# A change to a kernel

A Trainium2 kernel in Tile for eight cores. Each change is traced through the code before it is run; then its result is given, and at the end why.

## The inputs

From the reference program:

~~~python
D_MODEL = 2048
BATCH = 1
SEQ = 256
DEPTH = 2
EPS = 1e-6
MLA_HEADS = 8
MLA_Q_RANK = 512
MLA_KV_RANK = 256
MLA_NOPE = 128
MLA_ROPE = 64
MLA_V = 128
MLA_OUT = MLA_HEADS * MLA_V
ROPE_BASE = 10000.0
Q_BLOCK = 128
SSD_HEADS = 8
SSD_HEAD_DIM = 64
SSD_GROUPS = 2
SSD_STATE = 128
SSD_CONV = 4
SSD_CHUNK = 128
SSD_INNER = SSD_HEADS * SSD_HEAD_DIM
SSD_CONV_DIM = SSD_INNER + 2 * SSD_GROUPS * SSD_STATE
GLA_HEADS = 4
GLA_HEAD_K = 64
GLA_HEAD_V = 128
GLA_GATE_RANK = 16
GLA_GATE_TAU = 16.0
GLA_CHUNK = 64
GLA_KD = GLA_HEADS * GLA_HEAD_K
GLA_VD = GLA_HEADS * GLA_HEAD_V
D_FF = 5632
FFN_CONV = 3
D_MIX = MLA_OUT + SSD_INNER + GLA_VD
IN_SIZES = (MLA_Q_RANK, MLA_KV_RANK, MLA_ROPE,
            SSD_INNER, SSD_CONV_DIM, SSD_HEADS,
            GLA_KD, GLA_KD, GLA_VD, GLA_GATE_RANK, GLA_VD)
D_IN = MLA_Q_RANK + MLA_KV_RANK + MLA_ROPE + SSD_INNER + SSD_CONV_DIM + SSD_HEADS + 2 * GLA_KD + 2 * GLA_VD + GLA_GATE_RANK
~~~

The reference program's inputs, by name, type and shape, before any split over the cores:

~~~text
x: bfloat16 [1, 256, 2048]
attn_norm: bfloat16 [2, 2048]
w_in: bfloat16 [2, 2048, 3928]
mla_q_norm: bfloat16 [2, 512]
mla_w_uq: bfloat16 [2, 512, 1536]
mla_kv_norm: bfloat16 [2, 256]
mla_w_ukv: bfloat16 [2, 256, 2048]
ssd_conv_w: bfloat16 [2, 4, 1024]
ssd_conv_b: bfloat16 [2, 1024]
ssd_dt_bias: bfloat16 [2, 8]
ssd_a_log: bfloat16 [2, 8]
ssd_d: bfloat16 [2, 8]
ssd_norm: bfloat16 [2, 512]
gla_w_gk: bfloat16 [2, 16, 256]
gla_b_gk: bfloat16 [2, 256]
gla_norm: bfloat16 [2, 128]
w_out: bfloat16 [2, 2048, 2048]
ffn_norm: bfloat16 [2, 2048]
ffn_w_gate: bfloat16 [2, 2048, 5632]
ffn_w_up: bfloat16 [2, 2048, 5632]
ffn_dw_w: bfloat16 [2, 3, 5632]
ffn_dw_b: bfloat16 [2, 5632]
ffn_w_down: bfloat16 [2, 5632, 2048]
final_norm: bfloat16 [2048]
~~~

## The kernel

This version passes the check below. Parts that the changes do not touch are left out, as marked.

~~~python
import numpy as np
import concourse.bass as bass
from concourse import mybir
BF = mybir.dt.bfloat16
F32 = mybir.dt.float32
H = mybir.dt.float16
ACTF = mybir.ActivationFunctionType
ALU = mybir.AluOpType
AXL = mybir.AxisListType
AX = ("core_a", "core_b", "hbm")
G8 = [list(range(8))]
NEG = -1.0e30
def input_shard_spec():
    return {
        "x": (None, None, AX),
        "attn_norm": (None, AX),
        "ffn_norm": (None, AX),
        "final_norm": (AX,),
        "mla_w_uq": (None, None, AX),
        "mla_w_ukv": (None, None, AX),
        "w_out": (None, None, AX),
        "ffn_w_gate": (None, None, AX),
# ... lines 23 to 27 left out
def _consts():
# ... lines 29 to 45 left out
    MN = np.concatenate([mn, np.zeros((128, 128), np.float32), mn], axis=1)
# ... lines 47 to 61 left out
def kernel(tc, ins, outs):
# ... lines 63 to 68 left out
    V, S, P, T, SP = nc.vector, nc.scalar, nc.gpsimd, nc.tensor, nc.sync
    pid = nc.partition_id()
    from contextlib import ExitStack
    with ExitStack() as es:
# ... lines 73 to 77 left out
        BIG = {"grow": "bigA", "YC": "bigA", "DS0": "bigA", "ob0": "bigA", "DS1": "bigB", "ob1": "bigB", "garg": "bigB"}
        es.enter_context(tc.manual_schedule())
        def wk(shape, dt, name, bufs=1):
            return kp.tile(shape, dt, name=name, tag=BIG.get(name, name), bufs=bufs)
        NB = {"b": 5, "p": 1, "s": 2}
        def ps(name, dt=F32, tag="b"):
            w = 512 if dt == F32 else 1024
            return psp.tile([128, w], dt, name=name, tag=tag, bufs=NB[tag])
        def mm(out, lhsT, rhs, start, stop):
            return T.matmul(out, lhsT=lhsT, rhs=rhs, start=start, stop=stop, skip_group_check=True)
        act = S.activation
        def warm(n):
            pz = ps("pz", tag="s")
            for i in range(n):
                mm(pz[:, 0:256], identb, onesb, True, True)
        xl = wk([128, 2, 256], BF, "xl")
        SP.dma_start(xl[:], ins["x"][0].rearrange("(t p) c -> p t c", p=128))
        CA = cpool.tile([128, can.shape[1]], BF, name="CA")
        S.dma_start(CA[:], ca_d[:, :])
        identb = CA[:, 0:128]
        onesb = CA[:, 128:384]
        ga0 = cpool.tile([128, 2], BF, name="ga0")
        S.dma_start(ga0[:], ins["attn_norm"][0, :].rearrange("(j p) -> p j", p=128), allow_slow_non_contiguous=True)
        PR = wk([13, 704], BF, "PR")
        PRa = cpool.tile([12, 128], BF, name="PRa")
        PRMa = cpool.tile([128, 12], F32, name="PRMa")
        PRMn = cpool.tile([128, 4], F32, name="PRMn")
        zero2 = cpool.tile([128, 256], F32, name="zero2")
        dmy = cpool.tile([128, 1], F32, name="dmy")
        wgk = cpool.tile([128, 2, 128], BF, name="wgk")
        grow = wk([1, 2, 832], BF, "grow")
        uqt = cpool.tile([128, 5, 256], BF, name="uqt")
        kvt = cpool.tile([128, 4, 256], BF, name="kvt")
        identh_t = cpool.tile([128, 128], H, name="identh")
        identh = identh_t[:]
        onesh_t = cpool.tile([128, 128], H, name="onesh")
        onesh = onesh_t[:]
        cols = cpool.tile([128, 4], F32, name="cols")
        c16, qsc, chalf = cols[:, 0:1], cols[:, 1:2], cols[:, 2:3]
        half4 = cpool.tile([128, 4], F32, name="half4")
        PRM = cpool.tile([128, 6, 13], F32, name="PRM")
        CB = cpool.tile([128, cbn.shape[1]], BF, name="CB")
        FI = CB[:, 0:128]
# ... lines 121 to 123 left out
        MN = CB[:, 512:896]
        RP = cpool.tile([128, 256], F32, name="RP")
        rope = RP[:]
        U = cpool.tile([128, 384], H, name="U")
        U2 = cpool.tile([128, 256], H, name="U2")
        mmask = cpool.tile([128, 2], BF, name="mmask")
        spr = cpool.tile([1, 3, 2], BF, name="spr")
        sp3 = cpool.tile([128, 3, 2], F32, name="sp3")
        ngr = cpool.tile([1, 2, 128], BF, name="ngr")
        NG = cpool.tile([128, 2, 128], H, name="NG")
        gcol = cpool.tile([128, 2], F32, name="gcol")
        dgk = cpool.tile([128, 2, 4, 128], BF, name="dgk")
        wd5 = cpool.tile([128, 2048], BF, name="wd5")
        fa5 = cpool.tile([128, 256], H, name="fa5")
        dsk = cpool.tile([128, 2, 64], BF, name="dsk")
        Acol = cpool.tile([128, 2], F32, name="Acol")
# ... lines 140 to 154 left out
        def params_load0():
            P.dma_start(grow[0:1, :, 0:512], ins["mla_q_norm"][:, :].unsqueeze(0))
            P.dma_start(grow[0:1, :, 512:768], ins["mla_kv_norm"][:, :].unsqueeze(0))
# ... lines 158 to 174 left out
        def params_load2():
            d = P.dma_start
            for i, nm in enumerate(["ssd_dt_bias", "ssd_a_log", "ssd_d"]):
                d(spr[0:1, i, :], ins[nm][:, bass.ds(pid, 1)].rearrange("l o -> (l o)").unsqueeze(0), allow_slow_non_contiguous=True)
            d(ngr[0:1, :, 0:64], ins["gla_norm"][:, bass.ds((pid % 2) * 64, 64)].unsqueeze(0))
            d(ngr[0:1, :, 64:128], ins["ssd_norm"][:, bass.ds(pid * 64, 64)].unsqueeze(0))
        def params_a():
            V.tensor_copy(identh, identb)
            pgc = ps("pgc", tag="s")
            tpid = T.partition_id()
            for l in range(2):
                mm(pgc[0:104, l:l + 1], grow[0:1, l, bass.ds(tpid * 104, 104)], onesb[0:1, 0:1], True, True)
            V.tensor_copy(gcol[0:104, :], pgc[0:104, 0:2])
        def params_b():
            psr = ps("psr", tag="s")
            mm(psr[:, 0:6], onesb[0:1, 0:128], spr[0:1, :, :].rearrange("o a b -> o (a b)"), True, True)
            V.tensor_copy(sp3[:].rearrange("p a b -> p (a b)"), psr[:, 0:6])
            ppa = ps("ppa", BF, tag="s")
            T.transpose(ppa[:, 0:12], PRa[0:12, :], identb[0:12, 0:12])
            V.tensor_copy(PRMa[:], ppa[:, 0:12])
            V.tensor_scalar(PRMn[:, 0:2], PRMa[:, 10:12], 0.5, None, op0=ALU.mult)
            V.tensor_scalar(PRMn[:, 2:4], PRMa[:, 8:10], -1.0, None, op0=ALU.mult)
            for k in range(4):
                V.tensor_scalar(dgk[:, 0, k, :], identb, PRMa[:, k:k + 1], None, op0=ALU.mult)
        def params_c():
            ppr = ps("ppr", BF, tag="s")
            for m in range(6):
                n = 128 if m < 5 else 64
                T.transpose(ppr[0:n, 14 * m:14 * m + 13], PR[0:13, 128 * m:128 * m + n], identb[0:13, 0:13])
            pv6 = ppr[:, 0:84].rearrange("p (m c) -> p m c", c=14)
            V.tensor_copy(PRM[:, 0:5, :], pv6[:, 0:5, 0:13])
            V.tensor_copy(PRM[0:64, 5, :], pv6[0:64, 5, 0:13])
            for l in range(2):
                V.tensor_scalar(dsk[64:128, l, :], identb[64:128, 64:128], sp3[64:128, 2, l:l + 1], None, op0=ALU.mult)
        def params_d():
            for k in range(4):
                V.tensor_scalar(dgk[:, 1, k, :], identb, PRMa[:, 4 + k:5 + k], None, op0=ALU.mult)
        def params_n():
            png = ps("png", tag="s")
            mm(png[:, 0:256], onesb[0:1, 0:128], ngr[0:1, :, :].rearrange("o a b -> o (a b)"), True, True)
            V.tensor_copy(NG[:].rearrange("p a b -> p (a b)"), png[:, 0:256])
        def params_u():
            V.tensor_copy(U[:, 0:128], m01)
            V.memset(U[:, 128:384], 1.0)
            for h in range(2):
                V.tensor_copy(U2[:, 128 * h:128 * h + 128], m01)
        hold_on = [None]
        def hold(inst):
            hold_on[0] = inst
        def ld(out, in_, **kw):
            d = SP.dma_start(out, in_, **kw)
            if hold_on[0] is not None:
                tc.add_manual_dep(d.ins, hold_on[0].ins.name, mybir.DependencyInfo(mybir.DependencyClass.Sync, mybir.DependencyReason.DATA), reason="loads stand back for an exchange")
                hold_on[0] = None
        def emit(gen, n=None):
            k = 0
            while n is None or k < n:
                if next(gen, None) is None:
                    return
                k += 1
        def load_mla(l):
            uq, kv = uqt, kvt
            for h in range(2):
                SP.dma_start(uq[0:104, 2 * h:2 * h + 2, 0:192], ins["mla_w_uq"][l, 208 * h:208 * h + 208, :].rearrange("(s p) n -> p s n", p=104))
            SP.dma_start(uq[0:96, 4, 0:192], ins["mla_w_uq"][l, 416:512, :])
            SP.dma_start(kv[96:104, 0, :], ins["mla_w_ukv"][l, 0:8, :])
            SP.dma_start(kv[0:104, 1:3, :], ins["mla_w_ukv"][l, 8:216, :].rearrange("(s p) n -> p s n", p=104))
            SP.dma_start(kv[0:40, 3, :], ins["mla_w_ukv"][l, 216:256, :])
            return uq, kv
        def alloc_win():
            return (wpool.tile([128, 2, 8, 512], BF, name="w1", tag="w1", bufs=1),
                    wpool.tile([128, 2, 8, 129], BF, name="w2", tag="w2", bufs=1))
        def load_win(l, w1, w2, names, j):
            wi = ins["w_in"]
            segs = {
                "3": [(w1, 384, pid * 104, 104), (w1, 488, 3400, 16)],
                "v": [(w2, 0, pid * 64 + 2888, 64), (w2, 64, (pid + 1 - (pid % 2) * 2) * 64 + 2888, 64), (w2, 128, pid + 2368, 1)],
                "2": [(w1, 256, pid * 64 + 1856, 64), (w1, 320, pid * 64 + 1344, 64)],
                "0": [(w1, 0, (pid // 2) * 64 + 2376, 64), (w1, 64, (pid // 2) * 64 + 2632, 64)],
                "1": [(w1, 128, pid * 64 + 3416, 64), (w1, 192, pid * 64 + 832, 64)],
            }
            for nm in names:
                for (wt, o, c0, n) in segs[nm]:
                    cols = slice(c0, c0 + n) if isinstance(c0, int) else bass.ds(c0, n)
                    ld(wt[:, j, :, o:o + n], wi[l, :, cols].rearrange("(r j p) n -> j p r n", j=2, p=128)[j], allow_slow_non_contiguous=n == 1)
        def load_wout(l):
            wo = wpool.tile([128, 16, 256], BF, name="wo", tag="wo", bufs=1)
            src = ins["w_out"]
            for h in range(2):
                SP.dma_start(wo[0:64, 4 * h:4 * h + 4, :], src[l, 1536 + 256 * h:1792 + 256 * h, :].rearrange("(r p) n -> p r n", p=64))
                SP.dma_start(wo[64:128, 4 * h:4 * h + 4, :], src[l, 1024 + 256 * h:1280 + 256 * h, :].rearrange("(r p) n -> p r n", p=64))
            for h in range(4):
                SP.dma_start(wo[:, 8 + 2 * h:10 + 2 * h, :], src[l, 256 * h:256 * h + 256, :].rearrange("(r p) n -> p r n", p=128))
            return wo
        def mla_rot():
            V.tensor_scalar(uqt[0:104, :, 192:224], uqt[0:104, :, 160:192], -1.0, None, op0=ALU.mult)
            V.tensor_copy(uqt[0:104, :, 224:256], uqt[0:104, :, 128:160])
        def alloc_gu():
            return [wpool.tile([128, 4, 1408], BF, name="gu%d" % q, tag="gu%d" % q, bufs=1) for q in range(4)]
        def load_gu(l, gu, q):
            for r in range(4 * (q % 2), 4 * (q % 2) + 4):
                j = q // 2
                k0 = 256 * r + 128 * j
                gt = gu[q]
                for h in range(2):
                    ld(gt[:, r % 4, 352 * h:352 * h + 352], ins["ffn_w_gate"][l, k0:k0 + 128, 352 * h:352 * h + 352])
                    yield 1
                for h in range(2):
                    ld(gt[:, r % 4, 768 + 320 * h:1088 + 320 * h], ins["ffn_w_up"][l, k0:k0 + 128, 320 * h:320 * h + 320])
                    yield 1
                if r % 4 == 3:
                    h = r // 4
                    ld(gt[:, :, 704:768], ins["ffn_w_up"][l, 1024 * h:1024 * h + 1024, 640:704].rearrange("(r j p) n -> j p r n", j=2, p=128)[j])
                    yield 1
        def load_down(l):
            wd = [wpool.tile([128, 2048], BF, name="wd%d" % m, tag="wd%d" % m, bufs=1) for m in range(5)] + [wd5]
            for m in [5, 0, 1, 2, 3, 4]:
                n = 128 if m < 5 else 64
                for h in range(4):
                    ld(wd[m][0:n, 512 * h:512 * h + 512], ins["ffn_w_down"][l, 128 * m:128 * m + n, 512 * h:512 * h + 512])
            return wd
        X0 = [rpool.tile([128, 8, 256], H, name="X0%d" % j) for j in range(2)]
        X1 = [rpool.tile([128, 8, 256], H, name="X1%d" % j) for j in range(2)]
        SS0 = rpool.tile([128, 8, 4], F32, name="SS0")
        SS1 = rpool.tile([128, 8, 4], F32, name="SS1")
        MR = rpool.tile([128, 8, 256], H, name="MR")
        SSM = rpool.tile([128, 8, 4], F32, name="SSM")
        BC = rpool.tile([128, 8, 256], H, name="BC")
        YB = rpool.tile([128, 8, 256], H, name="YB")
        YA = rpool.tile([128, 8, 256], H, name="YA")
        SSY = rpool.tile([128, 8, 2], F32, name="SSY")
        DR = [YA, YB]
        recv = X0 + X1 + [SS0, SS1, MR, SSM, BC, YB, YA, SSY]
        NS = 40
        cc = es.enter_context(tc.collective(replica_groups=G8, shared_outs=[t[:] for t in recv], sems=NS))
        sems = list(cc.sems)
        def ag(out, in_, pat="R p f -> S p R f", how="repeat"):
            sem = sems.pop(0)
            inc = cc.remote_dma_broadcast_einops(out, in_, remote_sem=sem, **{how: pat})
            cc.wait_inc(sem, 16, acquire=[out])
        def sums(sq):
            pss = ps("pss", tag="s")
            for t in range(2):
                mm(pss[:, t:t + 1], sq[:, 128 * t:128 * t + 128], onesb[:, 0:1], True, True)
            return pss
        def send_x(Xb, j, xcol, gcl, defer=False):
            xp = wk([128, 256], H, "xp%d" % j)
            xi = V.tensor_scalar(xp[:], xcol, gcl, None, op0=ALU.mult)
            if defer and j == 1:
                hold(xi)
            ag(Xb[j][:], xp[:])
            sq = wk([128, 256], BF, "sq%d" % j)
            act(sq[:], xcol, ACTF.Square)
            return sq if defer else sums(sq)
        def last_t(j, xp):
            pt = ps("pt", H, tag="p")
            for t in range(2):
                T.transpose(pt[:, 128 * t:128 * t + 128], xp[:, 128 * t:128 * t + 128], identh)
            return pt
        def send_ss(SSb, pss_list):
            ssl = wk([128, 4], F32, "ssl")
            for j in range(2):
                V.tensor_copy(ssl[:, 2 * j:2 * j + 2], pss_list[j][:, 0:2])
            ag(SSb[:], ssl[:])
        def rstd(dst, src, scale, name):
            n = src.shape[-1]
            ve = wk([128, 4], F32, "ve" + name)
            V.tensor_scalar(ve[:, 0:n], src, scale, 1e-6, op0=ALU.mult, op1=ALU.add)
            P.tensor_tensor(dst, ve[:, 0:n], half4[:, 0:n], op=ALU.pow)
        def bcast_tok(rs, cols=(0, 1), tag="s"):
            dg = wk([128, 2, 128], H, "dg")
            for t in range(2):
                V.tensor_scalar(dg[:, t, :], identh, rs[:, cols[t]:cols[t] + 1], None, op0=ALU.mult)
            pb = ps("pb", tag=tag)
            mm(pb[:, 0:256], onesh, dg[:].rearrange("p a b -> p (a b)"), True, True)
            return pb
        def bcast_sb(rs, name, cols=(0, 1), dt=F32):
            pb = bcast_tok(rs, cols)
            rb = wk([128, 256], dt, name)
            act(rb[:], pb[:, 0:256], ACTF.Copy)
            return rb
        def rs_from(SSb, nm):
            ss = wk([128, 2], F32, "ss" + nm)
            V.tensor_reduce(ss[:], SSb[:].rearrange("p r (j t) -> p t r j", j=2), axis=AXL.XY, op=ALU.add)
            rs = wk([128, 2], F32, "rs" + nm)
            rstd(rs[:], ss[:], 1.0 / 2048, nm)
            return rs
# ... lines 362 to 384 left out
        wo = load_wout(0)
        gu = alloc_gu()
        emit(load_gu(0, gu, 0))
        emit(load_gu(0, gu, 1))
        g2, g3 = load_gu(0, gu, 2), load_gu(0, gu, 3)
        emit(g2, 8)
        u2 = wk([128, 260], H, "u2")
# ... lines 392 to 399 left out
        adt = wk([128, 4], F32, "adt")
        V.memset(adt[:], 0.0)
        params_a()
        def alloc_P():
            return [ps("P%d" % i) for i in range(4)] + [ps("P1x", tag="p")]
        def proj_j(nm, j):
            P3, PV, P0, P2, P1 = PT
            if nm == "v":
                for t in range(2):
                    for r in range(8):
                        mm(PV[:, 129 * t:129 * t + 129], X0[j][:, r, 128 * t:128 * t + 128], w2[:, j, r, :], j == 0 and r == 0 and t == 0, j == 1 and r == 7)
                return
            Pt, c0, n = {"3": (P3, 384, 120), "0": (P0, 0, 128), "2": (P2, 256, 128), "1": (P1, 128, 128)}[nm]
            for r in range(8):
                mm(Pt[0:n, 0:256], w1[:, j, r, c0:c0 + n], X0[j][:, r, :], j == 0 and r == 0, j == 1 and r == 7)
        PT = alloc_P()
        warm(14)
        for l in range(2):
            P3, PV, P0, P2, P1 = PT
            def proj(nm, l):
                for j in range(2) if l == 0 else (1,):
                    proj_j(nm, j)
# ... lines 422 to 438 left out
            for t in range(2):
                mm(pm[:, 2 * t:2 * t + 2], sq3[0:104, 128 * t:128 * t + 128], mmask[0:104, :], True, True)
            proj("v", l)
            ssm = wk([128, 2, 2], F32, "ssm")
            V.tensor_tensor(ssm[:], pm[:, 0:4].rearrange("p (t c) -> p t c", t=2), rs2[:].unsqueeze(2).to_broadcast([128, 2, 2]), op=ALU.mult)
            ag(SSM[:], ssm[:].rearrange("p t c -> p (t c)"))
            if l == 0:
                params_b()
            pg = ps("pg")
            mm(pg[:, 0:256], wgk[0:120, l, :], t3[0:120, :], True, True)
            gax = wk([128, 256], F32, "gax")
            act(gax[:], pg[:, 0:256], ACTF.Softplus, bias=PRMn[:, 2 + l:3 + l], scale=-1.0)
            dt = wk([128, 2], F32, "dt")
            for t in range(2):
                act(dt[:, t:t + 1], PV[:, 129 * t + 128:129 * t + 129], ACTF.Softplus, bias=sp3[:, 0, l:l + 1], scale=rs[:, t:t + 1])
            act(dmy[:], half4[:, 0:1], ACTF.Exp)
            if l == 0:
                act(Acol[:], sp3[:, 1, :], ACTF.Exp)
            vt = wk([128, 2, 128], H, "vt")
            for t in range(2):
                act(vt[:, t, :], PV[:, 129 * t:129 * t + 128], ACTF.Copy, scale=rs[:, t:t + 1])
            proj("2", l)
            gsc = wk([128, 256], F32, "gsc")
            V.tensor_tensor_scan(gsc[:], gax[:], zero2[:], 0.0, op0=ALU.add, op1=ALU.add)
            sg = wk([128, 256], F32, "sg")
            V.tensor_scalar(sg[:], gsc[:], c16, None, op0=ALU.mult)
            V.tensor_tensor(u2[:, 3:259], P2[:, 0:256], rb[:], op=ALU.mult)
            V.tensor_scalar(adt[:, 0:2], dt[:], Acol[:, l:l + 1], -1.0, op0=ALU.mult, op1=ALU.mult)
            V.tensor_copy(adt[:, 3:4], adt[:, 0:1])
            hl = wk([128, 2, 4], H, "hl")
            V.tensor_copy(hl[:, 0, :], adt[:])
            V.tensor_tensor(hl[:, 1, :], adt[:], hl[:, 0, :], op=ALU.subtract)
            qk = wk([128, 256], H, "qk")
            if l == 1:
                proj("0", l)
                V.scalar_tensor_tensor(qk[:], P0[:, 0:256], qsc, rb[:], op0=ALU.mult, op1=ALU.mult)
            garg = wk([128, 4, 256], F32, "garg")
            def garg_b(i):
                n, w = [(2, 128), (4, 64), (8, 32)][i]
                sgv = sg[:].rearrange("p (c w) -> p c w", w=w)
                V.tensor_tensor(garg[:, 1 + i, :].rearrange("p (c w) -> p c w", w=w), sgv, sgv[:, :, w // 2 - 1:w // 2].to_broadcast([128, n, w]), op=ALU.subtract)
            V.tensor_scalar(garg[:, 0, :], sg[:], sg[:, 127:128], 0.0, op0=ALU.subtract, op1=ALU.min)
            if l == 0:
                mla_rot()
                params_u()
                params_c()
            garg_b(0)
            pc = ps("pc")
            for k in range(4):
                mm(pc[:, 0:256], dgk[:, l, k, :], u2[:, k:k + 256], k == 0, k == 3)
            hth = wk([128, 256], F32, "hth")
            hti = act(hth[:], pc[:, 0:256], ACTF.Tanh, bias=PRMn[:, l:l + 1], scale=0.5)
            hx = wk([128, 256], F32, "hx")
            V.tensor_scalar(hx[:], pc[:, 0:256], 0.5, PRMn[:, l:l + 1], op0=ALU.mult, op1=ALU.add)
            bcx = wk([128, 256], H, "bcx")
            bci = V.scalar_tensor_tensor(bcx[:], hth[:], 1.0, hx[:], op0=ALU.add, op1=ALU.mult)
            if l == 1:
                hold(bci)
                emit(g0)
                wo = load_wout(1)
                g1 = load_gu(1, gu, 1)
                emit(g1, 9)
            ag(BC[0:64], bcx[0:64, :])
            sm4 = wk([128, 4], F32, "sm4")
            V.tensor_reduce(sm4[:], SSM[:].rearrange("p r c -> p c r"), axis=AXL.X, op=ALU.add)
            smv = sm4[:].rearrange("p (t c) -> p c t", t=2)
            V.tensor_scalar(smv[:, 0, :], smv[:, 0, :], 0.5, None, op0=ALU.mult)
            rm = wk([128, 4], F32, "rm")
            rstd(rm[:], sm4[:], 1.0 / 256, "m")
            pk2 = ps("pk2")
            mm(pk2[:, 0:256], selrot[0:104, :], MR[0:104, 7, :], True, True)
            pq2 = ps("pq2")
            for s in range(5):
# ... lines 512 to 516 left out
            V.tensor_tensor(tk[:], pk2[:, 0:256], rope, op=ALU.mult)
            tq = wk([128, 256], H, "tq")
            V.tensor_tensor(tq[:], pq2[:, 0:256], rope, op=ALU.mult)
            garg_b(1)
            garg_b(2)
            V.tensor_scalar(garg[:, 1:3, :], garg[:, 1:3, :], 0.0, None, op0=ALU.min)
            dgm = wk([128, 2, 128], H, "dg")
            for t in range(2):
                V.tensor_scalar(dgm[:, t, :], identh, rm[:, 2 * t + 1:2 * t + 2], None, op0=ALU.mult)
            V.tensor_scalar(garg[:, 3, :], garg[:, 3, :], 40.0, None, op0=ALU.min)
            pq = ps("pq")
            for s in range(5):
                mm(pq[:, 0:256], uq[0:104, s, 0:128], MR[0:104, s, :], s == 0, s == 4)
            prk = ps("prk", tag="s")
            mm(prk[:, 0:256], onesh, dgm[:].rearrange("p a b -> p (a b)"), True, True)
            rkb = wk([128, 256], F32, "rkb")
            act(rkb[:], prk[:, 0:256], ACTF.Copy)
            qn = wk([128, 256], H, "qn")
            act(qn[:], pq[:, 0:256], ACTF.Copy)
            pf = ps("pf")
            mm(pf[:, 0:256], FI, tk[:], True, True)
# ... lines 538 to 572 left out
            gk = wk([128, 4, 256], BF, "gk")
            def gate_qk():
                V.tensor_tensor(gk[0:64], ge[64:128], qk[64:128, :].unsqueeze(1).to_broadcast([64, 4, 256]), op=ALU.mult)
                V.tensor_tensor(gq[0:64], ge[0:64], qk[0:64, :].unsqueeze(1).to_broadcast([64, 4, 256]), op=ALU.mult)
            if l == 1:
                gate_qk()
            for t in range(2):
                n = 128 * (t + 1)
                psq = ps("psq")
                mm(psq[:, 0:n], qn[:, 128 * t:128 * t + 128], kn[:, 0:n], True, False)
                mm(psq[:, 0:n], tq[:, 128 * t:128 * t + 128], kd[:, 0:n], False, False)
                mm(psq[:, n - 128:n], identb, mlaneg, False, True)
                psqs.append(psq)
            def mla_max():
                ppl, dql = [], []
                for t in range(2):
                    n = 128 * (t + 1)
                    psq = psqs[t]
                    V.tensor_reduce(mx[:, t:t + 1], psq[:, 0:n], axis=AXL.X, op=ALU.max)
                    V.tensor_scalar(nb[:, t:t + 1], mx[:, t:t + 1], rqc[:, 2 * t:2 * t + 1], -1.0, op0=ALU.mult, op1=ALU.mult)
                    pp = wk([128, 256], H, "pp%d" % t)
                    act(pp[:, 0:n], psq[:, 0:n], ACTF.Exp, bias=nb[:, t:t + 1], scale=rqc[:, 2 * t:2 * t + 1], accum_out=sme[:, t:t + 1])
                    ppl.append(pp)
                return ppl, dql
            if l == 0:
                ppl, dql = mla_max()
                proj("0", l)
                V.scalar_tensor_tensor(qk[:], P0[:, 0:256], qsc, rb[:], op0=ALU.mult, op1=ALU.mult)
                params_n()
            pv = ps("pv")
            for t in range(2):
                for s in range(4):
                    mm(pv[:, 128 * t:128 * t + 128], MR[0:104, 4 + s, 128 * t:128 * t + 128], kv[0:104, s, 128:256], s == 0 and t == 0, s == 3)
            vm = wk([128, 2, 128], H, "vm")
            for t in range(2):
                act(vm[:, t, :], pv[:, 128 * t:128 * t + 128], ACTF.Copy, scale=rm[:, 2 * t + 1:2 * t + 2])
            psc = ps("psc", tag="s")
            goff = T.partition_id() // 4 * 2
            for i in range(2):
                mm(psc[:, 0:256], BC[0:64, bass.ds(goff + i, 1), 0:128].rearrange("p a f -> p (a f)"),
                   BC[0:64, bass.ds(goff + 4 + i, 1), :].rearrange("p a f -> p (a f)"), i == 0, False)
            for i in range(2):
                mm(psc[:, 256:384], BC[0:64, bass.ds(goff + i, 1), 128:256].rearrange("p a f -> p (a f)"),
                   BC[0:64, bass.ds(goff + 4 + i, 1), 128:256].rearrange("p a f -> p (a f)"), False, i == 1)
            proj("1", l)
            if l == 0:
                gate_qk()
            else:
                ppl, dql = mla_max()
            sT = wk([128, 384], BF, "sT")
            V.tensor_tensor(sT[:], psc[:, 0:384], dec[:], op=ALU.mult)
            rz = wk([128, 256], F32, "rz")
            V.scalar_tensor_tensor(rz[:], P1[:, 0:256], 0.5, rb[:], op0=ALU.mult, op1=ALU.mult)
            trz = wk([128, 256], F32, "trz")
            act(trz[:], rz[:], ACTF.Tanh)
            psd = ps("psd")
            mm(psd[:, 0:256], zw[0:64, :], gq[0:64, 0, :], True, False)
            mm(psd[:, 256:384], gk[0:64, 0, 0:128], gq[0:64, 0, 128:256], False, False)
            for c in range(2):
# ... lines 632 to 641 left out
            at = wk([128, 3, 128], H, "at")
            act(at[:, 1, :], psd[:, 256:384], ACTF.Copy)
            for c in range(2):
                V.tensor_tensor(at[:, 2 * c, :], psd[:, 128 * c:128 * c + 128], m01, op=ALU.mult)
            srz = wk([128, 256], F32, "srz")
            V.scalar_tensor_tensor(srz[:], trz[:], 1.0, rz[:], op0=ALU.add, op1=ALU.mult)
            py = ps("py")
            mm(py[64:128, 0:256], xdt[:, 0, :], sT[:, 0:256], True, False)
            mm(py[64:128, 0:256], dsk[64:128, l, :], bcx[64:128, :], False, False)
            mm(py[64:128, 128:256], xdt[:, 1, :], sT[:, 256:384], False, True)
            y2 = wk([128, 256], F32, "y2")
            V.tensor_tensor(y2[64:128, :], py[64:128, 0:256], srz[64:128, :], op=ALU.mult)
            ysq = wk([128, 256], BF, "ysq")
            act(ysq[64:128, :], y2[64:128, :], ACTF.Square)
            po = ps("po")
            mm(po[:, 0:256], vt[:, 0, :], at[:, 0:2, :].rearrange("p a b -> p (a b)"), True, False)
            mm(po[:, 128:256], vt[:, 1, :], at[:, 2, :], False, True)
            gsq = wk([128, 256], BF, "gsq")
            act(gsq[:], po[:, 0:256], ACTF.Square)
# ... lines 661 to 667 left out
            V.tensor_copy(ssy[:], pys[:, 0:2])
            ag(SSY[:], ssy[:])
            gr2 = wk([128, 2], F32, "gr2")
            rstd(gr2[:], pn[:, 0:2], 1.0 / 128, "g")
            warm(6)
            for t in range(2):
                V.reciprocal(rcp[:, t:t + 1], sme[:, t:t + 1])
                dq = wk([128, 128], H, "dq%d" % t)
                V.tensor_scalar(dq[:], identh, rcp[:, t:t + 1], None, op0=ALU.mult)
                dql.append(dq)
            ptp = ps("ptp")
            for t in range(2):
# ... lines 680 to 682 left out
            pT = wk([128, 3, 128], H, "pT")
            act(pT[:].rearrange("p a b -> p (a b)"), ptp[:, 0:384], ACTF.Copy)
            po2 = ps("po2")
            mm(po2[:, 0:256], vm[:, 0, :], pT[:, 0:2, :].rearrange("p a b -> p (a b)"), True, False)
            mm(po2[:, 128:256], vm[:, 1, :], pT[:, 2, :], False, True)
            Y1 = wk([128, 256], H, "Y1")
            act(Y1[:], po2[:, 0:256], ACTF.Copy)
            warm(6)
            V.tensor_tensor(y2[0:64, :], po[0:64, 0:256], srz[0:64, :], op=ALU.mult)
            sy = wk([128, 2], F32, "sy")
            V.tensor_reduce(sy[:], SSY[:].rearrange("p r t -> p t r"), axis=AXL.X, op=ALU.add)
            ry = wk([128, 2], F32, "ry")
            rstd(ry[:], sy[:], 1.0 / 512, "y")
# ... lines 696 to 698 left out
            for (lo, hi, rr, nm) in [(0, 64, gr2, "dg"), (64, 128, ry, "dgy")]:
# ... lines 700 to 702 left out
                mm(pnb[lo:hi, 0:256], NG[:, l, lo:hi], dgn[:].rearrange("p a b -> p (a b)"), True, True)
            hold(V.tensor_tensor(Y2[:], y2[:], pnb[:, 0:256], op=ALU.mult))
            if l == 0:
                emit(g2)
                emit(g3, 6)
            else:
                emit(g1)
                g2, g3 = load_gu(1, gu, 2), load_gu(1, gu, 3)
            ag(YB[:], Y2[:])
            pw = [ps("pw%d" % j) for j in range(2)]
            for j in range(2):
                for r in range(8):
                    mm(pw[j][:, 0:256], wo[:, 8 + r, 128 * j:128 * j + 128], YA[:, r, :], r == 0, False)
            x1 = [None, None]
            sqs = []
# ... lines 718 to 728 left out
            if l == 0:
                w1n, w2n = alloc_win()
                load_win(1, w1n, w2n, "320v1", 0)
                load_mla(1)
            PG = [ps("pgu%d" % m, tag="b" if m < 5 else "p") for m in range(6)]
            def ffn_mm(m, j):
                if m < 5:
                    for gi in range(2):
                        for r in range(8):
                            st = j == 0 and r == 0 and gi == 0
                            mm(PG[m][:, 256 * gi:256 * gi + 256], gu[j * 2 + r // 4][:, r % 4, 768 * gi + 128 * m:768 * gi + 128 * m + 128], X1[j][:, r, :], st, j == 1 and r == 7)
                else:
                    for r in range(8):
                        mm(PG[m][:, 0:256], gu[j * 2 + r // 4][:, r % 4, 640:768], X1[j][:, r, :], j == 0 and r == 0, j == 1 and r == 7)
# ... lines 743 to 748 left out
            def ffn_tail(pend):
                m, n, ut, fs = pend
                a = wk([128, 256], H, "fa%d" % m) if m < 5 else fa5
                V.tensor_tensor(a[0:n, :], ut[0:n, :], fs[0:n, :], op=ALU.mult)
                acts[m] = a
# ... lines 754 to 773 left out
            DS = [wk([128, 8, 256], H, "DS%d" % j) for j in range(2)]
            x2 = [None, None]
            pss = []
            def gnext(j):
                return PRM[:, j, 9:10] if l == 0 else PRM[:, j, 12:13]
            MO = [5, 0, 1, 2, 3, 4]
            def down_mm(pd, j, i, ms):
                for h in range(2):
                    c = 2 * (2 * i + h) + j
                    for m in ms:
                        mm(pd[:, 256 * h:256 * h + 256], wd[m][:, 128 * c:128 * c + 128], acts[m][:], m == 5 and h == 0, m == 4)
            sq2, xps = [None, None], [None, None]
            def reduce_x2(j):
                pu = ps("pu", tag="s")
                for r in range(8):
                    mm(pu[:, 0:256], identh, DR[j][:, r, :], r == 0, r == 7)
                x2[j] = wk([128, 256], F32, "xa%d" % j)
                V.tensor_tensor(x2[j][:], pu[:, 0:256], x1[j][:], op=ALU.add)
                sq = wk([128, 256], BF, "sq%d" % j)
                act(sq[:], x2[j][:], ACTF.Square)
                xp = wk([128, 256], H, "xp%d" % j)
                xi = V.tensor_scalar(xp[:], x2[j][:], gnext(j), None, op0=ALU.mult)
                if l == 0 and j == 1:
                    hold(xi)
                sq2[j], xps[j] = sq, xp
            def finish_x2(j):
                if l == 0:
                    ag(X0[j][:], xps[j][:])
                else:
                    pt = last_t(j, xps[j])
                    xt = wk([128, 256], H, "xt%d" % j)
                    if j == 0:
                        act(xt[:], pt[:, 0:256], ACTF.Copy)
                    else:
                        V.tensor_copy(xt[:], pt[:, 0:256])
                    ag(X0[j][:], xt[:])
            for j in range(2):
# ... lines 811 to 832 left out
                        finish_x2(0)
                if l == 0 and j == 0:
                    hold(di)
                    load_win(1, w1n, w2n, "320", 1)
                ag(DR[j][:], DS[j][:], pat="R p S f -> S p R f", how="rearrange")
            if l == 0:
                pss0 = sums(sq2[0])
                params_d()
                mla_rot()
                act(dmy[:], half4[:, 0:1], ACTF.Softplus)
                w1, w2 = w1n, w2n
                PT = alloc_P()
# ... lines 845 to 847 left out
            else:
                reduce_x2(0)
                finish_x2(0)
                pss0 = sums(sq2[0])
                warm(6)
            reduce_x2(1)
            if l == 0:
                gu = alloc_gu()
                load_win(1, w1n, w2n, "v1", 1)
                g0 = load_gu(1, gu, 0)
                emit(g0, 6)
            send_ss(SS0, [pss0, sums(sq2[1])])
            finish_x2(1)
            if l == 0:
# ... lines 862 to 877 left out
~~~

## The check

Each version is built for the chip and then run in the instruction-level simulator with its race detector on. The run must end, and the outputs must be finite and agree with the reference within bounds. A version can fail by a data race, a semaphore race, a deadlock, NaN or inf, wrong values, a read of memory that it has not written, or a refusal by the build. The simulator fills memory that was never written with NaN and refuses most reads of bytes that still belong to an earlier tile. Tile gives a tile its slot at its first write; tiles of one tag take their slots in the order in which the code first writes them, while other ready work may be reordered; a deadlock over slots is found when the kernel is built.

## Change 1, to the kernel above

~~~diff
--- before.py
+++ after.py
@@ -189,6 +189,8 @@
             psr = ps("psr", tag="s")
             mm(psr[:, 0:6], onesb[0:1, 0:128], spr[0:1, :, :].rearrange("o a b -> o (a b)"), True, True)
             V.tensor_copy(sp3[:].rearrange("p a b -> p (a b)"), psr[:, 0:6])
+            for l in range(2):
+                V.tensor_scalar(dsk[64:128, l, :], identb[64:128, 64:128], sp3[64:128, 2, l:l + 1], None, op0=ALU.mult)
             ppa = ps("ppa", BF, tag="s")
             T.transpose(ppa[:, 0:12], PRa[0:12, :], identb[0:12, 0:12])
             V.tensor_copy(PRMa[:], ppa[:, 0:12])
@@ -204,15 +206,13 @@
             pv6 = ppr[:, 0:84].rearrange("p (m c) -> p m c", c=14)
             V.tensor_copy(PRM[:, 0:5, :], pv6[:, 0:5, 0:13])
             V.tensor_copy(PRM[0:64, 5, :], pv6[0:64, 5, 0:13])
-            for l in range(2):
-                V.tensor_scalar(dsk[64:128, l, :], identb[64:128, 64:128], sp3[64:128, 2, l:l + 1], None, op0=ALU.mult)
         def params_d():
             for k in range(4):
                 V.tensor_scalar(dgk[:, 1, k, :], identb, PRMa[:, 4 + k:5 + k], None, op0=ALU.mult)
         def params_n():
             png = ps("png", tag="s")
             mm(png[:, 0:256], onesb[0:1, 0:128], ngr[0:1, :, :].rearrange("o a b -> o (a b)"), True, True)
-            V.tensor_copy(NG[:].rearrange("p a b -> p (a b)"), png[:, 0:256])
+            act(NG[:].rearrange("p a b -> p (a b)"), png[:, 0:256], ACTF.Copy)
         def params_u():
             V.tensor_copy(U[:, 0:128], m01)
             V.memset(U[:, 128:384], 1.0)
@@ -443,68 +443,70 @@
             V.tensor_tensor(ssm[:], pm[:, 0:4].rearrange("p (t c) -> p t c", t=2), rs2[:].unsqueeze(2).to_broadcast([128, 2, 2]), op=ALU.mult)
             ag(SSM[:], ssm[:].rearrange("p t c -> p (t c)"))
             if l == 0:
+                params_c()
                 params_b()
             pg = ps("pg")
             mm(pg[:, 0:256], wgk[0:120, l, :], t3[0:120, :], True, True)
             gax = wk([128, 256], F32, "gax")
             act(gax[:], pg[:, 0:256], ACTF.Softplus, bias=PRMn[:, 2 + l:3 + l], scale=-1.0)
+            act(gax[:], gax[:], ACTF.Copy, scale=c16)
             dt = wk([128, 2], F32, "dt")
             for t in range(2):
                 act(dt[:, t:t + 1], PV[:, 129 * t + 128:129 * t + 129], ACTF.Softplus, bias=sp3[:, 0, l:l + 1], scale=rs[:, t:t + 1])
             act(dmy[:], half4[:, 0:1], ACTF.Exp)
             if l == 0:
                 act(Acol[:], sp3[:, 1, :], ACTF.Exp)
-            vt = wk([128, 2, 128], H, "vt")
-            for t in range(2):
-                act(vt[:, t, :], PV[:, 129 * t:129 * t + 128], ACTF.Copy, scale=rs[:, t:t + 1])
+                act(Acol[:], Acol[:], ACTF.Copy, scale=-1.0)
+            act(adt[:, 0:2], dt[:], ACTF.Copy, scale=Acol[:, l:l + 1])
+            act(adt[:, 3:4], dt[:, 0:1], ACTF.Copy, scale=Acol[:, l:l + 1])
+            hl = wk([128, 2, 4], H, "hl")
+            act(hl[:, 0, :], adt[:], ACTF.Copy)
             proj("2", l)
-            gsc = wk([128, 256], F32, "gsc")
-            V.tensor_tensor_scan(gsc[:], gax[:], zero2[:], 0.0, op0=ALU.add, op1=ALU.add)
+            u2i = V.tensor_tensor(u2[:, 3:259], P2[:, 0:256], rb[:], op=ALU.mult)
             sg = wk([128, 256], F32, "sg")
-            V.tensor_scalar(sg[:], gsc[:], c16, None, op0=ALU.mult)
-            V.tensor_tensor(u2[:, 3:259], P2[:, 0:256], rb[:], op=ALU.mult)
-            V.tensor_scalar(adt[:, 0:2], dt[:], Acol[:, l:l + 1], -1.0, op0=ALU.mult, op1=ALU.mult)
-            V.tensor_copy(adt[:, 3:4], adt[:, 0:1])
-            hl = wk([128, 2, 4], H, "hl")
-            V.tensor_copy(hl[:, 0, :], adt[:])
-            V.tensor_tensor(hl[:, 1, :], adt[:], hl[:, 0, :], op=ALU.subtract)
+            V.tensor_tensor_scan(sg[:], gax[:], zero2[:], 0.0, op0=ALU.add, op1=ALU.add)
             qk = wk([128, 256], H, "qk")
             if l == 1:
                 proj("0", l)
-                V.scalar_tensor_tensor(qk[:], P0[:, 0:256], qsc, rb[:], op0=ALU.mult, op1=ALU.mult)
             garg = wk([128, 4, 256], F32, "garg")
             def garg_b(i):
                 n, w = [(2, 128), (4, 64), (8, 32)][i]
                 sgv = sg[:].rearrange("p (c w) -> p c w", w=w)
                 V.tensor_tensor(garg[:, 1 + i, :].rearrange("p (c w) -> p c w", w=w), sgv, sgv[:, :, w // 2 - 1:w // 2].to_broadcast([128, n, w]), op=ALU.subtract)
             V.tensor_scalar(garg[:, 0, :], sg[:], sg[:, 127:128], 0.0, op0=ALU.subtract, op1=ALU.min)
-            if l == 0:
-                mla_rot()
-                params_u()
-                params_c()
-            garg_b(0)
+            V.tensor_tensor(hl[:, 1, :], adt[:], hl[:, 0, :], op=ALU.subtract)
             pc = ps("pc")
             for k in range(4):
                 mm(pc[:, 0:256], dgk[:, l, k, :], u2[:, k:k + 256], k == 0, k == 3)
             hth = wk([128, 256], F32, "hth")
-            hti = act(hth[:], pc[:, 0:256], ACTF.Tanh, bias=PRMn[:, l:l + 1], scale=0.5)
+            act(hth[:], pc[:, 0:256], ACTF.Tanh, bias=PRMn[:, l:l + 1], scale=0.5)
             hx = wk([128, 256], F32, "hx")
-            V.tensor_scalar(hx[:], pc[:, 0:256], 0.5, PRMn[:, l:l + 1], op0=ALU.mult, op1=ALU.add)
-            bcx = wk([128, 256], H, "bcx")
-            bci = V.scalar_tensor_tensor(bcx[:], hth[:], 1.0, hx[:], op0=ALU.add, op1=ALU.mult)
-            if l == 1:
-                hold(bci)
-                emit(g0)
-                wo = load_wout(1)
-                g1 = load_gu(1, gu, 1)
-                emit(g1, 9)
-            ag(BC[0:64], bcx[0:64, :])
+            act(hx[:], pc[:, 0:256], ACTF.Identity, bias=PRMn[:, l:l + 1], scale=0.5)
+            vt = wk([128, 2, 128], H, "vt")
+            for t in range(2):
+                act(vt[:, t, :], PV[:, 129 * t:129 * t + 128], ACTF.Copy, scale=rs[:, t:t + 1])
             sm4 = wk([128, 4], F32, "sm4")
             V.tensor_reduce(sm4[:], SSM[:].rearrange("p r c -> p c r"), axis=AXL.X, op=ALU.add)
             smv = sm4[:].rearrange("p (t c) -> p c t", t=2)
             V.tensor_scalar(smv[:, 0, :], smv[:, 0, :], 0.5, None, op0=ALU.mult)
             rm = wk([128, 4], F32, "rm")
             rstd(rm[:], sm4[:], 1.0 / 256, "m")
+            if l == 0:
+                mla_rot()
+                params_u()
+            else:
+                V.scalar_tensor_tensor(qk[:], P0[:, 0:256], qsc, rb[:], op0=ALU.mult, op1=ALU.mult)
+            garg_b(0)
+            garg_b(1)
+            bcx = wk([128, 256], H, "bcx")
+            bci = V.scalar_tensor_tensor(bcx[:], hth[:], 1.0, hx[:], op0=ALU.add, op1=ALU.mult)
+            if l == 1:
+                hold(bci)
+                wo = load_wout(1)
+                g1, g2 = load_gu(1, gu, 1), load_gu(1, gu, 2)
+                emit(g1)
+                emit(g2, 4)
+            ag(BC[0:64], bcx[0:64, :])
             pk2 = ps("pk2")
             mm(pk2[:, 0:256], selrot[0:104, :], MR[0:104, 7, :], True, True)
             pq2 = ps("pq2")
@@ -517,7 +519,6 @@
             V.tensor_tensor(tk[:], pk2[:, 0:256], rope, op=ALU.mult)
             tq = wk([128, 256], H, "tq")
             V.tensor_tensor(tq[:], pq2[:, 0:256], rope, op=ALU.mult)
-            garg_b(1)
             garg_b(2)
             V.tensor_scalar(garg[:, 1:3, :], garg[:, 1:3, :], 0.0, None, op0=ALU.min)
             dgm = wk([128, 2, 128], H, "dg")
@@ -527,6 +528,8 @@
             pq = ps("pq")
             for s in range(5):
                 mm(pq[:, 0:256], uq[0:104, s, 0:128], MR[0:104, s, :], s == 0, s == 4)
+            if l == 0:
+                proj("0", l)
             prk = ps("prk", tag="s")
             mm(prk[:, 0:256], onesh, dgm[:].rearrange("p a b -> p (a b)"), True, True)
             rkb = wk([128, 256], F32, "rkb")
@@ -574,8 +577,9 @@
             def gate_qk():
                 V.tensor_tensor(gk[0:64], ge[64:128], qk[64:128, :].unsqueeze(1).to_broadcast([64, 4, 256]), op=ALU.mult)
                 V.tensor_tensor(gq[0:64], ge[0:64], qk[0:64, :].unsqueeze(1).to_broadcast([64, 4, 256]), op=ALU.mult)
-            if l == 1:
-                gate_qk()
+            if l == 0:
+                V.scalar_tensor_tensor(qk[:], P0[:, 0:256], qsc, rb[:], op0=ALU.mult, op1=ALU.mult)
+            gate_qk()
             for t in range(2):
                 n = 128 * (t + 1)
                 psq = ps("psq")
@@ -595,17 +599,11 @@
                     ppl.append(pp)
                 return ppl, dql
             if l == 0:
-                ppl, dql = mla_max()
-                proj("0", l)
-                V.scalar_tensor_tensor(qk[:], P0[:, 0:256], qsc, rb[:], op0=ALU.mult, op1=ALU.mult)
-                params_n()
+                proj("1", l)
             pv = ps("pv")
             for t in range(2):
                 for s in range(4):
                     mm(pv[:, 128 * t:128 * t + 128], MR[0:104, 4 + s, 128 * t:128 * t + 128], kv[0:104, s, 128:256], s == 0 and t == 0, s == 3)
-            vm = wk([128, 2, 128], H, "vm")
-            for t in range(2):
-                act(vm[:, t, :], pv[:, 128 * t:128 * t + 128], ACTF.Copy, scale=rm[:, 2 * t + 1:2 * t + 2])
             psc = ps("psc", tag="s")
             goff = T.partition_id() // 4 * 2
             for i in range(2):
@@ -614,17 +612,15 @@
             for i in range(2):
                 mm(psc[:, 256:384], BC[0:64, bass.ds(goff + i, 1), 128:256].rearrange("p a f -> p (a f)"),
                    BC[0:64, bass.ds(goff + 4 + i, 1), 128:256].rearrange("p a f -> p (a f)"), False, i == 1)
-            proj("1", l)
-            if l == 0:
-                gate_qk()
-            else:
-                ppl, dql = mla_max()
+            if l == 1:
+                proj("1", l)
             sT = wk([128, 384], BF, "sT")
             V.tensor_tensor(sT[:], psc[:, 0:384], dec[:], op=ALU.mult)
             rz = wk([128, 256], F32, "rz")
             V.scalar_tensor_tensor(rz[:], P1[:, 0:256], 0.5, rb[:], op0=ALU.mult, op1=ALU.mult)
             trz = wk([128, 256], F32, "trz")
             act(trz[:], rz[:], ACTF.Tanh)
+            ppl, dql = mla_max()
             psd = ps("psd")
             mm(psd[:, 0:256], zw[0:64, :], gq[0:64, 0, :], True, False)
             mm(psd[:, 256:384], gk[0:64, 0, 0:128], gq[0:64, 0, 128:256], False, False)
@@ -643,6 +639,11 @@
             act(at[:, 1, :], psd[:, 256:384], ACTF.Copy)
             for c in range(2):
                 V.tensor_tensor(at[:, 2 * c, :], psd[:, 128 * c:128 * c + 128], m01, op=ALU.mult)
+            if l == 0:
+                params_n()
+            vm = wk([128, 2, 128], H, "vm")
+            for t in range(2):
+                act(vm[:, t, :], pv[:, 128 * t:128 * t + 128], ACTF.Copy, scale=rm[:, 2 * t + 1:2 * t + 2])
             srz = wk([128, 256], F32, "srz")
             V.scalar_tensor_tensor(srz[:], trz[:], 1.0, rz[:], op0=ALU.add, op1=ALU.mult)
             py = ps("py")
@@ -653,6 +654,7 @@
             V.tensor_tensor(y2[64:128, :], py[64:128, 0:256], srz[64:128, :], op=ALU.mult)
             ysq = wk([128, 256], BF, "ysq")
             act(ysq[64:128, :], y2[64:128, :], ACTF.Square)
+            warm(2)
             po = ps("po")
             mm(po[:, 0:256], vt[:, 0, :], at[:, 0:2, :].rearrange("p a b -> p (a b)"), True, False)
             mm(po[:, 128:256], vt[:, 1, :], at[:, 2, :], False, True)
@@ -669,7 +671,7 @@
             ag(SSY[:], ssy[:])
             gr2 = wk([128, 2], F32, "gr2")
             rstd(gr2[:], pn[:, 0:2], 1.0 / 128, "g")
-            warm(6)
+            warm(4)
             for t in range(2):
                 V.reciprocal(rcp[:, t:t + 1], sme[:, t:t + 1])
                 dq = wk([128, 128], H, "dq%d" % t)
@@ -687,7 +689,6 @@
             mm(po2[:, 128:256], vm[:, 1, :], pT[:, 2, :], False, True)
             Y1 = wk([128, 256], H, "Y1")
             act(Y1[:], po2[:, 0:256], ACTF.Copy)
-            warm(6)
             V.tensor_tensor(y2[0:64, :], po[0:64, 0:256], srz[0:64, :], op=ALU.mult)
             sy = wk([128, 2], F32, "sy")
             V.tensor_reduce(sy[:], SSY[:].rearrange("p r t -> p t r"), axis=AXL.X, op=ALU.add)
@@ -706,9 +707,10 @@
                 emit(g2)
                 emit(g3, 6)
             else:
-                emit(g1)
-                g2, g3 = load_gu(1, gu, 2), load_gu(1, gu, 3)
+                g3 = load_gu(1, gu, 3)
+                emit(g2, 7)
             ag(YB[:], Y2[:])
+            warm(5 if l == 0 else 9)
             pw = [ps("pw%d" % j) for j in range(2)]
             for j in range(2):
                 for r in range(8):
@@ -730,6 +732,7 @@
                 w1n, w2n = alloc_win()
                 load_win(1, w1n, w2n, "320v1", 0)
                 load_mla(1)
+                load_win(1, w1n, w2n, "3v201", 1)
             PG = [ps("pgu%d" % m, tag="b" if m < 5 else "p") for m in range(6)]
             def ffn_mm(m, j):
                 if m < 5:
@@ -833,7 +836,9 @@
                         finish_x2(0)
                 if l == 0 and j == 0:
                     hold(di)
-                    load_win(1, w1n, w2n, "320", 1)
+                    gu = alloc_gu()
+                    g0 = load_gu(1, gu, 0)
+                    emit(g0, 7)
                 ag(DR[j][:], DS[j][:], pat="R p S f -> S p R f", how="rearrange")
             if l == 0:
                 pss0 = sums(sq2[0])
@@ -852,10 +857,7 @@
                 warm(6)
             reduce_x2(1)
             if l == 0:
-                gu = alloc_gu()
-                load_win(1, w1n, w2n, "v1", 1)
-                g0 = load_gu(1, gu, 0)
-                emit(g0, 6)
+                emit(g0)
             send_ss(SS0, [pss0, sums(sq2[1])])
             finish_x2(1)
             if l == 0:
~~~

### Trace

1. Hunks in order.
   - `params_b` gains the two `dsk` writes, `params_c` loses them; `params_n` copies `png` on ScalarE.
   - `params_c` moves ahead of `params_b`. `gax` is scaled in place, `Acol` negated in place, and `adt`, `hl[:, 0]` go to ScalarE. `gsc` disappears and `vt` moves after `hx`.
   - `hx` becomes an Identity activation. `sm4`/`rm`, `mla_rot`, `params_u`, the l=1 `qk` and `garg_b(0/1)` move. The l=1 loads become `wo`, all of `g1`, 4 of `g2`.
   - `proj("0")` for l=0 moves after `pq`, its `qk` to before `psq`; `gate_qk` runs in one place. `proj("1")`, `mla_max`, `vm` and `params_n` move.
   - `warm` counts change (PSUM tag `s`). 7 more of `g2` go before YB in l=1.
   - `load_win(..., 1)` moves up to the `alloc_win` point; `alloc_gu` and 7 of `g0` move into the down loop, the rest after `reduce_x2(1)`.

2. `dsk` and parameters. `dsk` reads `sp3[64:128, 2, l:l + 1]`; the line just above it writes all six columns of `sp3` from `psr`. The reader is the `py` matmul, far later. `params_c` needs `PR`; its load lies in a left-out line, but no printed load call stands between the new and the old place, so the load is traced before both. `PRM`'s readers come later. Tag `s` has 2 slots: `ppr`, `psr` and `ppa` are each consumed on VectorE before the next but one is written, so no slot is kept by a later reader.

3. `adt` arithmetic. Old: dt·Acol·(−1). New: `Acol` = exp(..), then `scale=-1.0` once under `l == 0`; both columns are negated, so l=1 reads a negated column without negating twice. `adt[:, 3:4]` is dt[:,0]·Acol, equal to `adt[:, 0:1]`; column 2 keeps the memset zero. `hl[:, 0]` is the rounded copy, and `hl[:, 1]` the VectorE difference taken afterwards. The printed lines show no other reader of `Acol`. A Copy with a `[128,1]` scale already has the form `scale=rs[:, t:t + 1]`, and the Trainium skill's ScalarE page gives scale as an immediate or a per-partition pointer. Values agree.

4. Scan. Does c16 commute with the sum? The initial state is 0.0 and `zero2` is added, so sum(c16·g) = c16·sum(g) up to rounding. `sg` is written whole before `garg` reads it. Whether a left-out line names `gsc` or `hti` cannot be seen; the printed readers use `sg` and `hth`.

5. `hx` = Identity(0.5·pc + PRMn) equals the old multiply-add. `PRMn` comes from `params_b`, earlier. `bcx` combines `hth` and `hx` as before.

6. `garg`. Planes 1 and 2 are written by `garg_b(0)` and `garg_b(1)`, both before the `min` over `1:3`; plane 3 by `garg_b(2)`, before the `min` with 40. `mla_rot` still precedes the `pq2` matmuls, which need `uqt[.., 128:256]`; of the matmuls, only `pc`, which does not read `uqt`, could be overtaken. `params_u` moves past no printed reader of `U` or `U2`.

7. Tag `b`, 5 slots, l=1. P3, PV, P0 and P2 may be filled at the end of l=0, leaving the fifth for `pg`. Then `u2` frees P2 and `gax` frees `pg`. P0 now lives until the moved `qk`, PV until the moved `vt`. At `pc` the live tiles are PV, P0, `pc`: three. `pk2` and `pq2` make five even if nothing were freed. VectorE's chain to `qk` (`sm4`, `rm` on GpSimd) waits on the SSM exchange, which every core sent earlier, and on nothing from `pk2`. No cycle.

8. Tag `b`, l=0. P0 is first written after `pq` and read by `qk` just before `psq`. `pk2` and `pq2` were read by `tk` and `tq` before `pq`, and `pq` by `qn` before `pf`, so of the printed tiles only P0 and `pf` are held into the left-out stretch. Would that stretch hold five others at once? Its tiles are not printed; a deadlock needs all five, and nothing printed shows that. At `psq` P0's reader is already traced.

9. Later `b` tiles. psq0, psq1, pv: three. `mla_max`, now before `psd`, reads both psq; `psd` makes four at most. `vm` reads `pv` before `py`. For l=0, P1 (tag `p`, one slot) is written before `pv` and read by `rz`; for l=1 `proj("1", l)` also precedes `rz`. No printed `p` tile is first written between. `ppl` and `dql` exist before `ptp`. `qk` is complete before `gate_qk` in both layers; `ge` is already formed there, since the l=1 call stood at that spot.

10. Tag `s`. `psc` is read by `sT`; `png` by the ScalarE copy directly after its matmul. A ScalarE PSUM read to fp16 SBUF is allowed. The `pz` tiles have no reader and free themselves. The warm after `ag(YB...)` follows the reader of `pnb`. NG is written before the `pnb` matmul reads it.

11. Exchanges. The order of `ag` calls is unchanged, so semaphores pair as before. `sm4` now reads SSM before BC is sent, which makes reuse of SSM in l=1 safer. X0's l=0 readers `proj("0")`, `proj("1")` feed results sent in YA or YB well before X0 is written again; MR's last reader `pv` still feeds YA.

12. Loads. `alloc_win`'s tiles already took their slots with the j=0 loads; "3v201" iterates five keys and covers every segment of j=1, so w1 and w2 are complete. The new `gu` in the j=0 down step: could it overwrite weights still to be read? Tile orders its first write after the old tile's readers; the `ffn_mm` definition uses the name `gu`, but its results `acts[m]` are what `down_mm` consumes, so its calls precede the rebinding.

13. Counts. `load_gu` yields 4·4+1 = 17. `g0`: 7 then 10, complete before l=1, so dropping `emit(g0)` there loses nothing. `g1`: 17. `g2`: 4 + 7 = 11, 6 left. Previously all 17 of both l=1 generators were left to hidden lines, so those lines must drain them, unless a count falls short; a smaller remainder only ends sooner.

14. Holds. `hold(di)` is taken by `g0`'s first load, `hold(xi)` by its eighth, `hold(bci)` by `g1`'s first (`load_wout` bypasses `ld`), the Y2 hold by `g2`'s fifth. Each names an instruction already issued that needs none of the loads behind it. No SP cycle.

15. No fault found. The riskiest new lifetime is P0 across the unprinted stretch in l=0, closed by `qk` before `psq` if that stretch keeps at most four other `b` tiles; next is the early `gu`, closed by Tile's release wait. The forecast is a pass, with the remaining doubt on a slot deadlock.

Verdict before the run: it passes the check (chance of passing: 83 in 100).

### Result

The version passed the check.

## Why change 1 passed

A near version read memory that it had not written, or went out of bounds:

~~~text
concourse.bass_interp.WorkerFailure: Worker process crashed during simulation: 1 (exit code 1), 7 (exit code 1)
Worker 1 raised RuntimeError: Attempt to read data for sbuf tensor dsk_152 (id: 37) accessed memory that's uninitialized
(The other workers' errors are in this exception's `raised`, and on stderr.)
~~~

From that version to this one:

~~~diff
--- before.py
+++ after.py
@@ -190,4 +190,6 @@
             mm(psr[:, 0:6], onesb[0:1, 0:128], spr[0:1, :, :].rearrange("o a b -> o (a b)"), True, True)
             V.tensor_copy(sp3[:].rearrange("p a b -> p (a b)"), psr[:, 0:6])
+            for l in range(2):
+                V.tensor_scalar(dsk[64:128, l, :], identb[64:128, 64:128], sp3[64:128, 2, l:l + 1], None, op0=ALU.mult)
             ppa = ps("ppa", BF, tag="s")
             T.transpose(ppa[:, 0:12], PRa[0:12, :], identb[0:12, 0:12])
@@ -205,6 +207,4 @@
             V.tensor_copy(PRM[:, 0:5, :], pv6[:, 0:5, 0:13])
             V.tensor_copy(PRM[0:64, 5, :], pv6[0:64, 5, 0:13])
-            for l in range(2):
-                V.tensor_scalar(dsk[64:128, l, :], identb[64:128, 64:128], sp3[64:128, 2, l:l + 1], None, op0=ALU.mult)
         def params_d():
             for k in range(4):
@@ -213,5 +213,5 @@
             png = ps("png", tag="s")
             mm(png[:, 0:256], onesb[0:1, 0:128], ngr[0:1, :, :].rearrange("o a b -> o (a b)"), True, True)
-            V.tensor_copy(NG[:].rearrange("p a b -> p (a b)"), png[:, 0:256])
+            act(NG[:].rearrange("p a b -> p (a b)"), png[:, 0:256], ACTF.Copy)
         def params_u():
             V.tensor_copy(U[:, 0:128], m01)
@@ -444,4 +444,5 @@
             ag(SSM[:], ssm[:].rearrange("p t c -> p (t c)"))
             if l == 0:
+                params_c()
                 params_b()
             pg = ps("pg")
@@ -639,4 +640,6 @@
             for c in range(2):
                 V.tensor_tensor(at[:, 2 * c, :], psd[:, 128 * c:128 * c + 128], m01, op=ALU.mult)
+            if l == 0:
+                params_n()
             vm = wk([128, 2, 128], H, "vm")
             for t in range(2):
@@ -669,7 +672,4 @@
             gr2 = wk([128, 2], F32, "gr2")
             rstd(gr2[:], pn[:, 0:2], 1.0 / 128, "g")
-            if l == 0:
-                params_c()
-                params_n()
             warm(4)
             for t in range(2):
~~~

The place that could most easily have broken is the `dsk` operand of `mm(py[64:128, 0:256], dsk[64:128, l, :], bcx[64:128, :], False, False)`. This change takes the two `dsk` writes out of `params_c`. They now stand in `params_b`, straight after `V.tensor_copy(sp3[:]...)`, which supplies their scalar. `params_b` runs under `l == 0` before `pg`, far ahead of `py`, so both layers' columns are written before the first read.

The near version shows what that placement prevents. It kept the `dsk` writes inside `params_c` and called `params_c()` after `rstd(gr2[:], pn[:, 0:2], 1.0 / 128, "g")`. That line follows the layer-0 `py` matmul. The first read of `dsk` was therefore traced before any write, Tile had no earlier write to order it after, and the simulator met NaN-filled bytes: "sbuf tensor dsk_152 ... accessed memory that's uninitialized". The rule comes from the checker's description and the message.

`params_n()` moved in the same way. Here it precedes `mm(pnb[lo:hi, 0:256], NG[:, l, lo:hi], ...)`, and it did so in the near version too. The message names only `dsk`.

The trace in hindsight. The forecast was right, and step 2 decided it: the `dsk` writes follow `sp3` and precede `py`. Step 15 ranks P0's lifetime and the early `gu` as riskiest, while the near run broke on `dsk`, which step 2 had closed.

Step 7 does not prove its count in "At `pc` the live tiles are PV, P0, `pc`: three". P3's last reader is not printed, so three is the count only if P3 is already released; with P3 held it is four. The conclusion survives, since `vt` and the moved `qk`, the last printed readers of PV and P0, stand before `pk2` in the code and wait for nothing from it.

Steps 8, 13 and 14 lean on left-out lines: the stretch between `pq` and `psq`, the final draining of `g2` and `g3`, and where `di` is issued. The pass settles the slot doubt of step 8 for the build. Chip behaviour: not run.

To carry over. When a parameter-setup helper is moved or split, list every tile it writes and find each tile's first reader in traced order, including readers in the first layer; a write traced after that reader gives no dependency to save it.
